# A change to a kernel

A Trainium2 kernel in raw Bass. Each change is traced through the code before it is run; then its result is given, and at the end why.

## The inputs

From the reference program:

~~~python
D_MODEL = 1024
BATCH = 1
SEQ = 256
DEPTH = 1
N_META = 16
NORM_EPS = 1e-6
HG_HEADS = 8
HG_DK = D_MODEL // HG_HEADS
HG_DV = D_MODEL // HG_HEADS
HG_WIDTH = HG_HEADS * HG_DK
HG_CHUNK = 16
MLA_HEADS = 8
QK_NOPE = 128
QK_ROPE = 64
V_HEAD = 128
Q_LORA = 256
KV_LORA = 256
ROPE_THETA = 10000.0
ATTN_BLOCK = 128
FFN_HIDDEN = ((8 * D_MODEL + 3 * 256 - 1) // (3 * 256)) * 256
IN_SIZES = (HG_WIDTH, HG_WIDTH, HG_WIDTH, HG_WIDTH,
            Q_LORA, KV_LORA, QK_ROPE,
            D_MODEL, D_MODEL)
IN_COLS = sum(IN_SIZES)
DEPTH_2 = 2
D_MIX = D_MODEL
D_CONV = D_MIX // 2
CONV_WIDTH = 31
N_HEADS = 8
HEAD_DIM = 64
D_ATTN = N_HEADS * HEAD_DIM
N_IDX_HEADS = 8
IDX_DIM = 64
TOPK_MAX = 256
Q_BLOCK = 64
POS_BLOCK = 128
LN_EPS = 1e-5
IDX_SCALE = IDX_DIM ** -0.5
IDX_W_SCALE = N_IDX_HEADS ** -0.5
DEEPNORM_ALPHA = (2.0 * DEPTH_2) ** 0.25
DEEPNORM_BETA = (8.0 * DEPTH_2) ** -0.25
D_IN = sum(IN_SIZES_2)
_drawn_inputs = setup_inputs
def setup_inputs(seed=0):
    out = dict(first_inputs(seed))
    for name, value in second_inputs(seed + 1).items():
        if name != "x":
            out[name + "_2"] = value
    return out
def setup_inputs(seed=0):
    import zlib
    import numpy as np
    out = dict(_drawn_inputs(seed))
    spreads = {}
    factors = {'b_gate': 6.228,
     'lb_logits': 2.87,
     'q_a_norm_g': 4.014,
     'kv_a_norm_g': 3.595,
     'ffn_post_g': 2.691,
     'conv_b_2': 8.0,
     'conv_ln_g_2': 8.0,
     'conv_ln_b_2': 8.0,
     'post_ln_g_2': 3.706,
     'post_ln_b_2': 4.009}
    for name, (base, spread) in spreads.items():
        noise = np.random.default_rng([zlib.crc32(name.encode()), seed]).standard_normal(out[name].shape)
        drawn = base * np.exp(spread * noise) if base else spread * noise
        out[name] = __import__('jax').numpy.asarray(drawn.astype(out[name].dtype))
    for name, factor in factors.items():
        out[name] = (out[name] * factor).astype(out[name].dtype)
    return out
~~~

## The kernel

This version passes the check below. Parts that the changes do not touch are left out, as marked.

~~~python
from contextlib import ExitStack
import numpy as np
import concourse.bass as bass
from concourse import mybir
F32 = mybir.dt.float32
F32R = mybir.dt.float32r
U32 = mybir.dt.uint32
ALU = mybir.AluOpType
ACT = mybir.ActivationFunctionType
P = 128
META = 16
SEQ = 256
L = META + SEQ
D = 1024
DC = D // P
HEADS = 8
EPS_RMS = 1e-6
EPS_LN = 1e-5
NEG = -3.0e38
# ... lines 20 to 32 left out
HD = 64
TOPK = min(256, L // 4)
ROUNDS = -(-TOPK // 8)
IDX_SCALE = float(HD) ** -0.5
# ... lines 37 to 41 left out
CONST = {}
# ... lines 43 to 48 left out
def shape_constants():
    c = np.zeros((P, N_CONST), np.float32)
    def put(name, a):
        at, n = CONST[name]
# ... lines 53 to 71 left out
    for name, first, rows in (("causal_m", 0, META), ("causal_0", META, P), ("causal_1", META + P, P)):
# ... lines 73 to 76 left out
VEC_LIST = [("mix_pre_g", 8), ("mix_post_g", 8), ("ffn_pre_g", 8), ("ffn_post_g", 8), ("b_gate", 16),
# ... lines 78 to 126 left out
def part(name, c):
    return f"{name}{c // 2}", c % 2
# ... lines 129 to 134 left out
TAPS_AT_GATE = {1: 18, 2: 23}
# ... lines 136 to 141 left out
ORDER = [(n, i) for n, k in (("c0", 2), ("c1", 2), ("kpe", 1)) for i in range(k)]
# ... lines 143 to 168 left out
CHUNK = {c: i for i, c in enumerate(ORDER)}
# ... lines 170 to 179 left out
BANK = [_g % 2 for _g in range(len(ORDER))]
# ... lines 181 to 183 left out
PS_AT = [0] * len(ORDER)
# ... lines 185 to 206 left out
def bass_blocks(nc, a, out):
    ctx = ExitStack()
    with ctx:
        def sb(name, shape, dt=F32):
            return ctx.enter_context(nc.sbuf_tensor(name, shape, dt))
        sems = {}
        def sem(name):
            if name not in sems:
                sems[name] = ctx.enter_context(nc.semaphore(name))
            return sems[name]
# ... lines 217 to 249 left out
        PS = ctx.enter_context(nc.psum_tensor("PS", [P, 8, 512], F32))
        def cst(name, rows=P):
            at, n = CONST[name]
            return const[0:rows, at:at + n]
        ident, rotm, cosT, sinT = cst("ident"), cst("rot"), cst("cos"), cst("sin")
# ... lines 255 to 292 left out
        kiT, kir, qiT, qir = z(L), z(2, L), z(4, L), z(4, L)
# ... lines 294 to 297 left out
        k2r = z(HEADS, L)
        q2, k2 = z(4, L), z(4, L)
        assert z.at <= 10752, z.at
        z = Zone(zoneB)
        q2r = z(4, L)
# ... lines 303 to 305 left out
        relu = z(2, L)
        score = z(2, L)
        rope2_a = z(2, L)
        sel = z(2, L)
# ... lines 310 to 329 left out
        def piece_views(i):
            name, m = PIECES[i]
            width, row, col, rows, n = pieces(name)[m]
            src = slot(name)[:, row * width:(row + rows) * width].rearrange("p (k n) -> p k n", n=width)[:, :, col:col + n]
            return (src,) + tuple(w[:, i % PAIRS, 0:n * rows].rearrange("p (k n) -> p k n", n=n) for w in (w_hi, w_lo))
        def out_of_psum(eng, name, m=0):
            by, count = OUT[CHUNK[name, m]]
            eng.wait_ge(sem(by), count)
        def tap_weight(l, j, c):
            return cols[:, TAP_COL[l] + CC * j + c:TAP_COL[l] + CC * j + c + 1]
        Q_TILES = [(META, P, META + P), (META + P, P, L)]
# ... lines 341 to 345 left out
        CAUSAL = {0: "causal_m", META: "causal_0", META + P: "causal_1"}
        block = ctx.enter_context(nc.Block())
        @block.sync
        def _(sp):
# ... lines 350 to 352 left out
            def free(name):
                before = PREV[name]
                if before in MLA_USED:
                    sp.wait_ge(sem("chunk_done"), CHUNK[MLA_USED[before]] + 1)
                elif before is not None:
                    sp.wait_ge(sem("w_lo"), SPLIT[before, len(pieces(before)) - 1] + 1)
            def full(name, ins):
                ins.then_inc(sem(f"slot{SLOT[name]}_full"), 16)
# ... lines 361 to 374 left out
            def load_twice(name, w, n, cols_):
                free(name)
                dst = slot(name)[:, 0:DC * (n + 64)].rearrange("p (k n) -> p k n", k=DC)
# ... lines 378 to 413 left out
        def _(pe):
# ... lines 415 to 419 left out
            def done(ins):
                ins.then_inc(sem("chunk_done"), 1)
# ... lines 422 to 434 left out
            def chunk(name, m, x, t0=0, ready=None, free=None):
# ... lines 436 to 444 left out
                rows = hi_w.shape[2]
# ... lines 446 to 546 left out
            def rope(tag, i, src, bank):
                if i >= 2:
                    pe.wait_ge(sem(f"{tag}_roped"), i - 1)
                rows, n = src.shape
                mm(PS[0:rows, bank + i % 2, 0:n], rotm[0:rows, 0:rows], src, start=True, stop=True)\
                    .then_inc(sem(f"{tag}_rope"), 1)
# ... lines 553 to 565 left out
            def attention_step(i, tag, steps, s_mm, o_mm, p_buf, pt_buf, probs, lag, o_banks):
                n = len(steps)
                if i < n:
                    if i >= 2:
                        pe.wait_ge(sem(f"{tag}_masked"), i - 1)
                    s_mm(steps[i], PS[:, 2 + i % 2, :]).then_inc(sem(f"{tag}_scores"), 1)
                j = i - lag
                if 0 <= j < n:
                    h, q0, nq, nk = steps[j]
# ... lines 575 to 582 left out
                if 0 <= j < n:
                    h, q0, nq, nk = steps[j]
# ... lines 585 to 592 left out
            def mla_scores(step, b):
                h, q0, nq, nk = step
# ... lines 595 to 683 left out
            def ffo_chunk(c):
# ... lines 685 to 689 left out
                for q in range(4):
# ... lines 691 to 693 left out
                    for i in range(hi_w.shape[1]):
# ... lines 695 to 697 left out
                        last = three(PS[:, BANK[g], PS_AT[g]:PS_AT[g] + SEQ], hi_w[:, i, :], lo_w[:, i, :], hid_hi[:, k, :], hid_lo[:, k, :],
# ... lines 699 to 703 left out
            for l in range(DEPTH2):
                T = f"L{l}"
                q_from = 0 if l == 0 else META
                n_q = L - q_from
# ... lines 708 to 710 left out
                chunk(f"{T}kw", 0, X)
                for m in range(5):
                    chunk(*part(f"{T}qi", m) if m < 4 else part(f"{T}q", 0), X, q_from)
                    out_of_psum(pe, *part(f"{T}qi", m - 1) if m else (f"{T}kw", 0))
                    rope("i", 5 * l + m, qiT[:, m - 1, q_from:L] if m else kiT[0:HD, :], 4)
                    if m == 0:
                        g = CHUNK[f"{T}kw", 1]
                        bank_free(g)
                        for t in range(2):
                            last = nc.tensor.transpose(PS[:, BANK[g], 8 * t:8 * t + 8],
                                                       kiT[HD:HD + HEADS, META + t * P:META + (t + 1) * P],
                                                       ident[HD:HD + HEADS, HD:HD + HEADS])
                        done(last)
                chunk(*part(f"{T}q", 1), X, q_from)
                pe.wait_ge(sem("i_roped"), 5 * (l + 1))
                out_of_psum(pe, *part(f"{T}a", 0))
                pe.wait_ge(sem("ki_twin"), 16 * (l + 1))
                pe.wait_ge(sem("pads"), l + 1)
                for s in range(16):
                    t, h = divmod(s, HEADS)
# ... lines 731 to 736 stand in the diff
                        n, m = IDX_FILL[s // 2]
                        chunk(*part(f"{T}{n}", m), X, q_from if n == "q" else 0)
                for i, (n, m) in enumerate(ROPE_FILL):
                    chunk(*part(f"{T}{n}", m), X, 0 if n == "v" else q_from)
                    if i == 0:
                        pe.wait_ge(sem("score"), 16 * (l + 1))
                    out_of_psum(pe, *part(f"{T}{'q' if i < 4 else 'k'}", i % 4))
                    rope("q", 8 * l + i, q2[:, i, q_from:L] if i < 4 else k2[:, i - 4, :], 4)
                out_of_psum(pe, *part(f"{T}v", 3))
                for x, (t0, n) in enumerate(KEY_CHUNKS):
                    g = CHUNK[f"{T}vt", x]
                    bank_free(g)
                    for c in range(4):
                        last = nc.tensor.transpose(PS[0:n, BANK[g], c * P:(c + 1) * P], vT2[:, c, t0:t0 + n], ident)
                    done(last)
                def dsa_attention(i):
# ... lines 753 to 760 stand in the diff
                        else:
                            pe.wait_ge(sem("meta_q"), HEADS)
                            for h in range(HEADS):
                                last = mm(b, meta_q[:, h // 2, :], k2r[:, h, 0:META], start=(h == 0), stop=(h == HEADS - 1))
                        last.then_inc(sem(f"{A}_scores"), 1)
                    j = i - DSA_LAG
                    if 0 <= j < DSA_N[l]:
                        t, h, width, _, _ = dsa_step(j)
                        if j < DSA_TILES:
                            pe.wait_ge(sem(f"{A}_exp"), j + 1)
                        else:
                            pe.wait_ge(sem("meta_p"), 1)
                        if j >= 2:
                            pe.wait_ge(sem(f"{A}_pt_out"), j - 1)
                        p, b = at2_p[:, j % (DSA_LAG + 1), :], PS[:, 4 + j % 2, :]
                        if j < DSA_TILES:
                            for k0 in range(0, width, P):
                                last = nc.tensor.transpose(b[:, k0:k0 + P], p[:, k0:k0 + P], ident)
                        else:
                            last = nc.tensor.transpose(b[0:META, 0:P], p[:, 0:META], ident)
                        last.then_inc(sem(f"{A}_pt"), 1)
                    j = i - DSA_LAG - 1
                    if 0 <= j < DSA_TILES:
                        t, h, width, _, _ = dsa_step(j)
                        pe.wait_ge(sem(f"{A}_pt_out"), j + 1)
                        if j == HEADS:
                            pe.wait_ge(sem("att_o_out"), 2 * l + 1)
                        for k0 in range(0, width, P):
# ... lines 789 to 795 stand in the diff
                    dsa_attention(s)
                    if s == CLN_STEP[l]:
                        pe.wait_ge(sem("acc_out"), 2 * l + 2)
                        pe.wait_ge(sem("first_taps"), CC)
                        for c in range(CC):
                            last = mm(PS[:, 7, 0:n_q], mean_of(CONV_C), acc[:, c, q_from:L], start=(c == 0),
                                      stop=(c == CC - 1))
                        last.then_inc(sem(f"{T}cln_mean"), 1)
                    if s == CLN_STEP[l] + 3:
                        for c in range(CC):
                            pe.wait_ge(sem(f"sq_{T}cln"), c + 1)
                            last = mm(PS[:, 7, 0:n_q], mean_of(CONV_C), cln_sq[:, c, 0:n_q], start=(c == 0),
# ... lines 808 to 814 left out
                for c in range(4):
                    if l == 0:
                        for h in (2 * c, 2 * c + 1):
                            r = slice(h % 2 * HD, h % 2 * HD + HD)
                            mm(PS[r, TURN_BANKS[c], 0:META], v2[0:META, 0, h * HD:(h + 1) * HD],
# ... lines 820 to 837 left out
            for half in range(2):
                pe.wait_ge(sem("h_post"), DC * (DEPTH2 - 1) + 4 * half + 4)
                for t in range(2):
                    g = CHUNK["out", 2 * half + t]
                    bank_free(g)
                    for c in range(4):
                        last = nc.tensor.transpose(PS[:, BANK[g], c * P:(c + 1) * P],
# ... lines 845 to 847 left out
        def _(pool):
            sub = nc.gpsimd.tensor_tensor
            def lo_piece(i):
                src, hi_w, lo_w = piece_views(i)
# ... lines 852 to 855 left out
                sub(lo_w, src, hi_w, ALU.subtract).then_inc(sem("w_lo"), 1)
# ... lines 857 to 859 left out
            def lo_x(tag, c, dst, src, hi_):
                pool.wait_ge(sem(f"hi_{tag}"), c + 1)
                sub(dst, src, hi_, ALU.subtract).then_inc(sem(f"lo_{tag}"), 1)
            def first_taps(l, c):
# ... lines 864 to 871 left out
                sub(taps, windows, w.to_broadcast([P, META, TAPS]), ALU.mult).then_inc(sem("first_tap"), 1)
# ... lines 873 to 885 left out
            pool.wait_ge(sem("chunk_done"), CHUNK["start", DC + 1] + 1)
# ... lines 887 to 942 left out
        def _(act):
            af = nc.scalar.activation
            def take(name, m, dst, f=ACT.Copy, rows=P, c0=0, n=L, view=None, count=True, ahead=True, **kw):
                g = CHUNK[name, m]
                act.wait_ge(sem("chunk_done"), g + 1)
                src = PS[0:rows, BANK[g], PS_AT[g] + c0:PS_AT[g] + c0 + n]
                ins = af(dst, view(src) if view else src, f, **kw)
                if count:
                    ins.then_inc(sem("chunk_out"), 1)
                    if g in ENDS and ahead:
                        round_piece(ENDS[g] + PAIRS)
            def round_after(name, m):
                g = CHUNK[name, m]
                act.wait_ge(sem("chunk_done"), g + 1)
                round_piece(ENDS[g] + PAIRS)
            def round_piece(i):
                if i < len(PIECES):
                    src, hi_w, _ = piece_views(i)
                    w_ready(act, PIECES[i][0])
                    af(hi_w, src, ACT.Copy).then_inc(sem("w_hi"), 1)
# ... lines 963 to 965 left out
            def split(tag, c, dst, src, ready):
                act.wait_ge(*ready)
                af(dst, src, ACT.Copy).then_inc(sem(f"hi_{tag}"), 1)
            def squares(tag, c, src, wait, n, added=False):
# ... lines 970 to 972 left out
                af(sq[:, c % 2, 0:n], src, ACT.Square).then_inc(sem(f"sq_{tag}"), 1)
            def std(tag, sums, bank, eps, dst, guard=None):
# ... lines 975 to 978 left out
                af(dst, PS[:, bank, 0:dst.shape[1]], ACT.Sqrt, bias=eps).then_inc(sem(f"std_{tag}"), 1)
# ... lines 980 to 990 left out
            af(x_rs, x_sums, ACT.Sqrt, scale=1.0 / D, bias=eps_rms).then_inc(sem("x_std"), 1)
            act.wait_ge(sem("x_inv"), 1)
            for half in range(2):
                cols_ = slice(512 * half, 512 * half + 512)
                af(x_nrm[:, 0, cols_], x_tok[:, 0, cols_], ACT.Copy, scale=x_rs[:, 0:1]).then_inc(sem(f"x_nrm{half}"), 1)
            act.wait_ge(sem("cols_in"), 16)
            for c in range(DC):
                act.wait_ge(sem("x_turned"), c + 1)
                af(x_hi[:, c, :], PS[:, 4 + c % 4, 0:L], ACT.Copy, scale=vec("mix_pre_g", c)).then_inc(sem("hi_pre"), 1)
# ... lines 1000 to 1041 left out
            def attention_step(i, tag, steps, s_buf, p_buf, pt_buf, r_buf, o_of, lag, late):
                n = len(steps)
                def exp():
                    h, q0, nq, nk = steps[i]
                    act.wait_ge(sem(f"{tag}_masked"), i + 1)
# ... lines 1047 to 1054 left out
                if 0 <= j < n:
                    h, q0, nq, nk = steps[j]
# ... lines 1057 to 1060 left out
                    af(pt_buf[:, j % 2, 0:width], PS[:, 4 + j % 2, 0:width], ACT.Copy).then_inc(sem(f"{tag}_pt_out"), 1)
                j = i - lag - 1
                if 0 <= j < n:
                    h, q0, nq, nk = steps[j]
                    act.wait_ge(sem(f"{tag}_o"), j + 1)
                    dst = o_of(h, q0, nq)
# ... lines 1067 to 1070 left out
                    else:
                        af(dst, PS[:, 6 + j % 2, 0:nq], ACT.Copy).then_inc(sem(f"{tag}_o_out"), 1)
                if i < n and late:
                    exp()
                if i < n and not late:
                    h, q0, nq, nk = steps[i]
                    act.wait_ge(sem(f"{tag}_inv"), i + 1)
                    af(p_buf[0:nq, i % (lag + 1), 0:nk], p_buf[0:nq, i % (lag + 1), 0:nk], ACT.Copy,
                       scale=r_buf[0:nq, i % 8, 1:2]).then_inc(sem(f"{tag}_probs"), 1)
# ... lines 1080 to 1112 left out
            for h in range(HEADS):
                act.wait_ge(sem("mla_o_out"), 2 * h + 2)
                af(x_hi[:, h, META:L], o_mla[:, h, :], ACT.Copy).then_inc(sem("hi_mla"), 1)
            warm(ACT.Sqrt)
            for h in range(HEADS):
                g = CHUNK["o", h]
                act.wait_ge(sem("chunk_done"), g + 1)
                af(o_sq[:, h, :], PS[:, BANK[g], 0:SEQ], ACT.Square).then_inc(sem("sq_hg"), 1)
# ... lines 1121 to 1135 left out
            for c in range(DC):
                g = CHUNK[part("mix", c)]
                squares("post", c, PS[:, BANK[g], PS_AT[g]:PS_AT[g] + SEQ],
                        lambda: act.wait_ge(sem("chunk_done"), g + 1), SEQ, added=True)
                round_piece(ENDS[g] + PAIRS)
            std("post", DC - 1, 2, eps_rms, nrm[:, 0, 0:SEQ])
            for c in range(DC):
                act.wait_ge(sem("h_mid"), c + 1)
                if c % 2:
                    af(u_t[:, c // 2, 0:SEQ], hT[:, c, META:L], ACT.Copy, scale=vec("ffn_pre_g", c))
                af(x_hi[:, c, META:L], hT[:, c, META:L], ACT.Copy, scale=vec("ffn_pre_g", c)).then_inc(sem("hi_fpre"), 1)
# ... lines 1147 to 1161 left out
            for c in range(DC):
# ... lines 1163 to 1166 left out
                squares("fpost", c, PS[:, BANK[g], PS_AT[g]:PS_AT[g] + SEQ],
                        lambda: act.wait_ge(sem("chunk_done"), g + 1), SEQ, added=True)
                round_piece(SPLIT[f"ffo{2 * c + 1}", 1] + PAIRS)
            std("fpost", DC - 1, 2, eps_rms, nrm[:, 0, 0:SEQ])
            for c in range(DC):
                split("L0h", c, x_hi[:, c, :], hT[:, c, :], (sem("h_ready"), c + 1))
            for l in range(DEPTH2):
                T = f"L{l}"
                q_from = 0 if l == 0 else META
                n_q = L - q_from
                def take_acc(pair):
                    act.wait_ge(sem(f"{T}tap"), 2 * TAPS * (pair + 1))
                    af(acc[:, 2 * pair:2 * pair + 2, META:L], PS[:, 6 + pair, :].rearrange("p (c t) -> p c t", c=2),
                       ACT.Copy).then_inc(sem("acc_out"), 1)
                for half in range(2):
                    for c in (2 * half, 2 * half + 1):
# ... lines 1183 to 1192 stand in the diff
                        act.wait_ge(sem("pads"), l + 1)
                        act.dma_start(kir[HD:P, 1, :], kir[0:HD, 0, :]).then_inc(sem("ki_twin"), 16)
                def take_proj(n, m):
                    dst = dict(q=q2[:, m, q_from:L], k=k2[:, m, :], v=vT2[:, m, :], zc=szc[:, m, q_from:L],
                               za=sza[:, m, q_from:L])[n]
                    take(*part(f"{T}{n}", m), dst, n=L if n in ("k", "v") else n_q)
                for n, m in IDX_FIRST:
                    take_proj(n, m)
                for s in range(16):
                    t, h = divmod(s, HEADS)
                    nk = Q_TILES[t][2]
# ... lines 1204 to 1217 stand in the diff
                            r = slice(h % 2 * HD, h % 2 * HD + HD)
                            af(meta_q[r, h // 2, h * META:(h + 1) * META], q2r[r, h // 2, 0:META], ACT.Copy)\
                                .then_inc(sem("meta_q"), 1)
                for x, (t0, n) in enumerate(KEY_CHUNKS):
                    take(f"{T}vt", x, v2[0:n, x, :], rows=n, n=512)
                def dsa_attention(i):
                    A = f"{T}att"
                    j = i - DSA_LAG
                    if 0 <= j < DSA_N[l]:
                        width = dsa_step(j)[2]
                        act.wait_ge(sem(f"{A}_pt"), j + 1)
                        if j >= DSA_TILES:
                            af(meta_pt[0:META, :], PS[0:META, 4 + j % 2, 0:P], ACT.Copy).then_inc(sem(f"{A}_pt_out"), 1)
                        else:
                            if j >= 2:
                                act.wait_ge(sem(f"{A}_o"), j - 1)
                            af(at2_pt[:, j % 2, 0:width], PS[:, 4 + j % 2, 0:width], ACT.Copy).then_inc(sem(f"{A}_pt_out"), 1)
                    if i < DSA_N[l]:
                        nk = dsa_step(i)[4]
                        act.wait_ge(sem(f"{A}_masked"), i + 1)
                        if i > DSA_LAG:
                            act.wait_ge(sem(f"{A}_pt"), i - DSA_LAG)
                        af(at2_p[:, i % (DSA_LAG + 1), 0:nk], at2_s[:, i % 2, 0:nk], ACT.Exp, scale=-1.0,
                           bias=at2_min[:, i:i + 1], accum_out=at2_sum[:, i:i + 1]).then_inc(sem(f"{A}_exp"), 1)
                for s in range(DSA_N[l] + DSA_LAG + 1):
                    dsa_attention(s)
                    if s == DSA_N[l] + DSA_LAG:
                        out_of_psum(act, *part(f"{T}za", 2))
                        af(szc[:, :, q_from:L], szc[:, :, q_from:L], ACT.Silu).then_inc(sem("z_gates"), 1)
                        for c in range(CC):
                            act.wait_ge(sem(f"{T}cln_scaled"), c + 1)
                            af(ycat[:, c, q_from:L], acc[:, c, q_from:L], ACT.Silu, scale=vec("conv_ln_g_2", 4 * l + c),
                               bias=vec("conv_ln_b_2", 4 * l + c)).then_inc(sem("c_silu"), 1)
                        af(sza[:, 0:3, q_from:L], sza[:, 0:3, q_from:L], ACT.Silu).then_inc(sem("z_gates"), 1)
                    for n, m in z_chunks(l, s):
                        last = (n, m) == ("za", 3)
                        take(*part(f"{T}{n}", m), (szc if n == "zc" else sza)[:, m, q_from:L],
                             ACT.Silu if last else ACT.Copy, n=n_q, ahead=not last)
                    if s == CLN_STEP[l] - 1:
                        take_acc(1)
                    if s == CLN_STEP[l] + 2:
                        for c in range(CC):
                            act.wait_ge(sem(f"{T}cln_centred"), c + 1)
                            af(cln_sq[:, c, 0:n_q], acc[:, c, q_from:L], ACT.Square).then_inc(sem(f"sq_{T}cln"), 1)
                    if s == CLN_STEP[l] + 4:
                        std(f"{T}cln", 1, 7, eps_ln, nrm[:, 0, 0:n_q])
                act.wait_ge(sem("chunk_done"), CHUNK[f"{T}za1", 1] + 1)
# ... lines 1265 to 1274 left out
                af(sq[:, 0, 0:n_q], PS[:, 5, 0:n_q], ACT.Square).then_inc(sem("pln_m2"), 1)
                round_after(*part(f"{T}wo", DC - 1))
                act.wait_ge(sem("pln_z"), pln(l, "var"))
                af(sq[:, 1, 0:n_q], sq[:, 1, 0:n_q], ACT.Sqrt, bias=eps_ln).then_inc(sem("std_pln"), 1)
# ... lines 1279 to 1288 left out
        def _(dve):
            v = nc.vector
            order = [0]
            def link(ins):
                order[0] += 1
                ins.then_inc(sem("dve_order"), 1)
                dve.wait_ge(sem("dve_order"), order[0])
# ... lines 1296 to 1303 left out
            v.tensor_tensor_reduce(out=x_nrm[:, 1, :], in0=x, in1=x, scale=1.0, scalar=0.0, op0=ALU.mult,
                                   op1=ALU.add, accum_out=x_sums[:, 1:2]).then_inc(sem("x_sums"), 1)
# ... lines 1306 to 1310 left out
            for half in range(2):
                cols_ = slice(512 * half, 512 * half + 512)
                for t, rows, x in ((1, P, x_tok[:, 1, cols_]), (2, META, m_tok[0:META, 0, cols_])):
                    v.tensor_scalar(x_nrm[0:rows, t, cols_], x, x_rs[0:rows, t:t + 1], None, ALU.mult)\
                        .then_inc(sem(f"x_nrm{half}"), 1)
            for i in range(BY_DVE):
                src, hi_w, _ = piece_views(i)
                w_ready(dve, PIECES[i][0])
                v.tensor_copy(hi_w, src).then_inc(sem("first_w_hi"), 1)
            dve.wait_ge(sem("cols_in"), 16)
            for c in range(DC):
                dve.wait_ge(sem("hi_pre"), c + 1)
                v.scalar_tensor_tensor(out=x_lo[:, c, :], in0=PS[:, 4 + c % 4, 0:L], scalar=vec("mix_pre_g", c),
                                       in1=x_hi[:, c, :], op0=ALU.mult, op1=ALU.subtract).then_inc(sem("lo_pre"), 1)
            l0 = cols[:, VEC["lb_logits"]:VEC["lb_logits"] + 8]
            l1 = cols[:, VEC["lb_logits"] + 8:VEC["lb_logits"] + 16]
            link(v.tensor_tensor(lb_m, l0, l1, ALU.max))
            v.tensor_tensor(lb_e0, l0, lb_m, ALU.subtract).then_inc(sem("lb_shift"), 1)
            v.tensor_tensor(lb_e1, l1, lb_m, ALU.subtract).then_inc(sem("lb_shift"), 1)
            def rstd(tag, count, buf):
                dve.wait_ge(sem(f"std_{tag}"), count)
                link(v.reciprocal(buf, buf))
            def add_squares(tag, total=nrm[:, 0, 0:SEQ], square=lambda c: sq[:, c % 2, 0:SEQ]):
                for c in range(1, DC - 1):
# ... lines 1335 to 1337 left out
                    v.tensor_tensor(total, total if c > 1 else square(0), square(c), ALU.add).then_inc(sem(f"sum_{tag}"), 1)
            def split(tag, dst, src):
                v.tensor_copy(dst, src).then_inc(sem(f"hi_{tag}"), 1)
            for tag, b, first, name in (("cq", 0, 0, "q_a_norm_g"), ("ckv", 1, 2, "kv_a_norm_g")):
                rstd(tag, 1, nrm[:, b, :])
                for c in range(2):
                    v.scalar_tensor_tensor(out=c_nrm[:, first + c, :], in0=c_raw[:, first + c, :],
                                           scalar=vec(name, c), in1=nrm[:, b, :],
                                           op0=ALU.mult, op1=ALU.mult).then_inc(sem("c_nrm"), 1)
            def rope(tag, i, src, dsts, t0, n, ta, bank):
                rows = src.shape[0]
                rot_, cos_ = PS[0:rows, bank + i % 2, 0:n], ta[0:rows, i % 2, 0:n]
                v.tensor_tensor(cos_, src, cosT[0:rows, t0:t0 + n], ALU.mult)
                dve.wait_ge(sem(f"{tag}_rope"), i + 1)
                v.tensor_tensor(rot_, rot_, sinT[0:rows, t0:t0 + n], ALU.mult).then_inc(sem(f"{tag}_rope_out"), 1)
                dve.wait_ge(sem(f"{tag}_rope_out"), i + 1)
                at = 0
# ... lines 1355 to 1360 stand in the diff
            out_of_psum(dve, "wqb", 11)
            for i in range(4):
                rope("mla", i, qpe[:, i, :], [qpe[:, i, :]], META, SEQ, rope_a, 6)
            dve.wait_ge(sem("mla_pads"), 1)
            rope("mla", 4, kpe, [kpr[0:HD, 0, :], kpr[HD:P, 1, :]], 0, L, rope_a, 6)
            def attention_step(i, tag, steps, scale, mask_of, s_buf, r_buf, lag):
                if i < len(steps):
                    h, q0, nq, nk = steps[i]
                    dve.wait_ge(sem(f"{tag}_scores"), i + 1)
                    if i >= 2:
                        dve.wait_ge(sem(f"{tag}_exp"), i - 1)
                    v.tensor_tensor_reduce(out=s_buf[0:nq, i % 2, 0:nk], in0=PS[0:nq, 2 + i % 2, 0:nk],
                                           in1=mask_of(q0, nq, nk), scale=-scale, scalar=BIG,
                                           op0=ALU.add, op1=ALU.min,
                                           accum_out=r_buf[0:nq, i % 8, 0:1]).then_inc(sem(f"{tag}_masked"), 1)
# ... lines 1376 to 1381 left out
            link(v.tensor_tensor(lb_m, lb_e0, lb_e1, ALU.add))
            link(v.reciprocal(lb_m, lb_m))
            link(v.tensor_tensor(lb, lb_e0, lb_m, ALU.mult))
            link(v.tensor_scalar(oml, lb, -1.0, 1.0, ALU.mult, ALU.add))
            def forget(h):
                v.tensor_scalar(hf[:, h, :], hf[:, h, :], oml[:, h:h + 1], lb[:, h:h + 1], ALU.mult, ALU.add)\
                    .then_inc(sem("f_ready"), 1)
            for s in range(MLA_N):
                attention_step(s, "mla", MLA_STEPS, MLA_SCALE, lambda q0, nq, nk: cst(CAUSAL[q0])[0:nq, :], att_s, att_r, 0)
# ... lines 1391 to 1394 left out
            for half in range(2):
# ... lines 1396 to 1399 left out
                s = slice(1088 * half, 1088 * half + 1088)
                v.tensor_scalar(flat["k"][:, s], flat["f"][:, s], -1.0, 1.0, ALU.mult, ALU.add)\
                    .then_inc(sem("level_ready"), 1)
            dve.wait_ge(sem("mla_o"), MLA_N)
            out_of_psum(dve, "vT", HEADS - 1)
            lvl = cst("level").rearrange("p (l n) -> p l n", n=P)
            blocks = [flat["f"]]
            at = 0
            for lv in range(4):
                n = HEADS * L >> (lv + 1)
                blocks.append(tree[:, at:at + n])
                at += n
# ... lines 1412 to 1414 left out
            for lv in range(LEVELS + 1):
                for half in range(2):
                    for b in range(2):
                        i = 4 * lv + 2 * half + b
                        dve.wait_ge(sem("level_done"), i + 1)
                        dst = scoresT[:, 8 * half + 4 * b:8 * half + 4 * b + 4, :]
                        src = PS[:, 2 + 2 * half + b, :].rearrange("p (j n) -> p j n", n=P)
                        m = lvl[:, lv:lv + 1, :].to_broadcast([P, 4, P])
                        if lv == 0:
                            v.tensor_tensor(dst, src, m, ALU.mult).then_inc(sem("level_masked"), 1)
                        else:
                            v.copy_predicated(dst, m.bitcast(U32), src).then_inc(sem("level_masked"), 1)
# ... lines 1427 to 1457 left out
                    v.tensor_tensor(k_lo, k_lo, hi_, ALU.mult).then_inc(sem("level_ready"), 1)
            for h in range(HEADS):
                g = CHUNK["S", h]
                dve.wait_ge(sem("chunk_done"), g + 1)
                link(v.tensor_copy(S1[:, h, :], PS[:, BANK[g], 0:P]))
                v.scalar_tensor_tensor(out=S2[:, h, :], in0=S1[:, h, :], scalar=t128[:, h, 0:1],
                                       in1=PS[:, BANK[g], P:2 * P], op0=ALU.mult, op1=ALU.add).then_inc(sem("state"), 1)
# ... lines 1465 to 1468 left out
            for pair in range(HEADS // 2):
                rstd("hg", pair + 1, PS[:, 2 + pair, :])
                rs = PS[:, 2 + pair, :].rearrange("p (a b) -> p a b", a=2)
                for h in (0, 1):
                    ins = v.scalar_tensor_tensor(out=rs[:, h, :], in0=o_h[:, 2 * pair + h, :], scalar=vec("hg_norm_g", 0),
# ... lines 1474 to 1482 left out
            dve.wait_ge(sem("chunk_done"), CHUNK["mlo3", 1] + 1)
            for c in range(DC):
                g = CHUNK[part("hgo", c)]
                dve.wait_ge(sem("chunk_done"), g + 1)
                y = PS[:, BANK[g], 0:SEQ]
                link(v.tensor_tensor(y, y, gates[:, c, :], ALU.mult))
                v.tensor_tensor(ya[:, c, :], y, y_mla[:, c, :], ALU.add).then_inc(sem("gated"), 1)
            add_squares("post")
            rstd("post", 1, nrm[:, 0, 0:SEQ])
            def add_normed(name, gain, by, then=None):
                for c in range(DC + 1):
                    if c < DC:
# ... lines 1495 to 1497 left out
                        v.scalar_tensor_tensor(out=y, in0=y, scalar=vec(gain, c), in1=nrm[:, 0, 0:SEQ],
                                               op0=ALU.mult, op1=ALU.mult).then_inc(sem("dve_order"), 1)
                    if c:
                        g = CHUNK[name(c - 1)]
                        y = PS[:, BANK[g], PS_AT[g]:PS_AT[g] + SEQ]
                        dve.wait_ge(sem("dve_order"), order[0] - (c < DC))
                        v.tensor_tensor(hT[:, c - 1, META:L], hT[:, c - 1, META:L], y, ALU.add).then_inc(sem(by), 1)
# ... lines 1505 to 1517 left out
            def scaled(j, up_):
                g = CHUNK[ffi_chunk(j, up_)]
                y = PS[:, BANK[g], 0:SEQ]
                dve.wait_ge(sem("chunk_done"), g + 1)
                return y, v.tensor_tensor(y, y, nrm[:, 1, 0:SEQ], ALU.mult)
            for j in range(0, FC, 2):
                for i in (j, j + 1):
                    scaled(i, 0)[1].then_inc(sem("f_gate"), 1)
                for i in (j, j + 1):
                    y, ins = scaled(i, 1)
                    link(ins)
                    out_of_psum(dve, *ffi_chunk(i, 0))
                    v.tensor_tensor(hid[:, i % 4, :], hid[:, i % 4, :], y, ALU.mult).then_inc(sem("gated"), 1)
# ... lines 1531 to 1534 left out
            link(v.tensor_copy(hT[:, :, 0:META], meta_rows[:, :].rearrange("p (c t) -> p c t", c=DC)))
            add_normed(lambda c: ("ffo", c), "ffn_post_g", "h_ready")
            v.memset(upad[:, :, 0:TAPS - 1], 0.0)
            v.memset(top8[:, :, :], NEG)
            for l in range(DEPTH2):
                T = f"L{l}"
                q_from = 0 if l == 0 else META
                n_all = L - q_from
                def taps(first, last):
                    for i in range(first, last):
                        pair, j, c = i // (2 * TAPS), i % (2 * TAPS) // 2, i // (2 * TAPS) * 2 + i % 2
                        w, total = tap_weight(l, j, c), PS[:, 6 + pair, i % 2 * SEQ:i % 2 * SEQ + SEQ]
                        if j == 0:
                            ins = v.tensor_scalar(total, upad[:, c, META:L], w, vec("conv_b_2", 4 * l + c), ALU.mult, ALU.add)
                        else:
                            dve.wait_ge(sem(f"{T}tap"), i - 1)
                            ins = v.scalar_tensor_tensor(out=total, in0=upad[:, c, META + j:j + L], scalar=w, in1=total,
                                                         op0=ALU.mult, op1=ALU.add)
                        ins.then_inc(sem(f"{T}tap"), 1)
                def gate_u(c):
                    out_of_psum(dve, *part(f"{T}g", c))
                    g = CHUNK[part(f"{T}a", c)]
                    dve.wait_ge(sem("chunk_done"), g + 1)
                    v.tensor_tensor(upad[:, c, TAPS - 1:TAPS - 1 + L], PS[:, BANK[g], 0:L], gsig[:, c, :], ALU.mult)\
                        .then_inc(sem("gated"), 1)
                    dve.wait_ge(sem("gated"), OUT[g][1])
                at = 0
                for c in range(CC):
                    gate_u(c)
                    if c in TAPS_AT_GATE:
                        taps(at, TAPS_AT_GATE[c])
                        at = TAPS_AT_GATE[c]
                for i in range(5):
# ... lines 1568 to 1579 stand in the diff
                    dve.wait_ge(sem("relu"), 16 * l + s + 1)
# ... lines 1581 to 1594 stand in the diff
                    for t in range(2):
                        nk = Q_TILES[t][2]
                        dve.wait_ge(sem("top"), 4 * (ROUNDS * l + r) + 2)
                        if r == ROUNDS - 1 and TOPK % 8:
                            link(v.memset(top8[:, t, TOPK % 8:8], NEG))
# ... lines 1600 to 1617 stand in the diff
                        v.tensor_tensor(src(c), src(c), PS[:, bank_, 0:n_all], ALU.subtract).then_inc(sem(f"{tag}_centred"), 1)
                def scale(tag, count, src):
                    rstd(tag, 1, nrm[:, 0, 0:n_all])
                    dve.wait_ge(sem(f"sq_{tag}"), count)
                    for c in range(count):
                        v.tensor_tensor(src(c), src(c), nrm[:, 0, 0:n_all], ALU.mult).then_inc(sem(f"{tag}_scaled"), 1)
                def normed(t):
                    link(v.reciprocal(at2_sum[:, HEADS * t:HEADS * t + HEADS], at2_sum[:, HEADS * t:HEADS * t + HEADS]))
                    dve.wait_ge(sem(f"{T}att_o"), HEADS * t + HEADS)
                    inv = at2_sum[:, HEADS * t:HEADS * t + HEADS].rearrange("p (h o) -> p h o", o=1)
                    v.tensor_tensor(o_tok[:, t, :].rearrange("p (h d) -> p h d", h=HEADS),
                                    PS[:, 6, :].rearrange("p (h d) -> p h d", h=HEADS),
                                    inv.to_broadcast([P, HEADS, HD]), ALU.mult).then_inc(sem("att_o_out"), 1)
                for s in range(DSA_N[l] + DSA_LAG + 1):
                    A = f"{T}att"
                    if s < DSA_N[l]:
                        t, h, _, _, nk = dsa_step(s)
                        dve.wait_ge(sem(f"{A}_scores"), s + 1)
                        if s >= 2:
                            dve.wait_ge(sem(f"{A}_exp"), s - 1)
                        v.tensor_tensor_reduce(out=at2_s[:, s % 2, 0:nk], in0=PS[:, 2 + s % 2, 0:nk],
# ... lines 1639 to 1644 stand in the diff
                            last = DSA_TILES
                            p = at2_p[:, last % (DSA_LAG + 1), 0:META]
                            link(v.reciprocal(at2_sum[:, last:last + 1], at2_sum[:, last:last + 1]))
                            v.tensor_scalar(p, p, at2_sum[:, last:last + 1], None, ALU.mult).then_inc(sem("meta_p"), 1)
                    if s in (HEADS + DSA_LAG, DSA_TILES + DSA_LAG):
                        dve.wait_ge(sem(f"{A}_exp"), s - DSA_LAG)
                        normed(s // HEADS - 1)
                    if s < CLN_STEP[l]:
                        a_, b_ = (at + x * (CC * TAPS - at) // CLN_STEP[l] for x in (s, s + 1))
                        taps(a_, b_)
                    if s == CLN_STEP[l] + 1:
                        centre(f"{T}cln", CC, lambda c: acc[:, c, q_from:L], 7)
                    if s == CLN_STEP[l] + 5:
                        scale(f"{T}cln", CC, lambda c: acc[:, c, q_from:L])
                dve.wait_ge(sem("z_gates"), 2 * l + 1)
                for c in range(CC):
                    dve.wait_ge(sem("c_silu"), CC * l + c + 1)
                    v.tensor_tensor(ycat[:, c, q_from:L], ycat[:, c, q_from:L], szc[:, c, q_from:L], ALU.mult)\
                        .then_inc(sem("y"), 1)
                dve.wait_ge(sem("z_gates"), 2 * l + 2)
                out_of_psum(dve, *part(f"{T}za", 3))
                for c in range(CC):
                    dve.wait_ge(sem("o_turned"), 4 * l + c + 1)
                    v.tensor_tensor(ycat[:, CC + c, q_from:L], PS[:, TURN_BANKS[c], q_from:L], sza[:, c, q_from:L],
                                    ALU.mult).then_inc(sem("y"), 1)
                n = n_all
                z = [zT[:, c, q_from:L] for c in range(DC)]
                h = [hT[:, c, q_from:L] for c in range(DC)]
                y = [PS[:, BANK[CHUNK[part(f"{T}wo", c)]], 0:n] for c in range(DC)]
# ... lines 1674 to 1677 left out
                def step(name, ins):
                    steps.append(name)
                    ins.then_inc(sem("pln_z"), 1)
                def residual(c):
                    step(f"h{c}", v.scalar_tensor_tensor(out=z[c], in0=h[c], scalar=ALPHA, in1=shift,
                                                         op0=ALU.mult, op1=ALU.subtract))
                def shifted(c):
                    dve.wait_ge(sem("chunk_done"), CHUNK[part(f"{T}wo", c)] + 1)
                    after(f"h{c}")
                    step(f"z{c}", v.tensor_tensor(z[c], z[c], y[c], ALU.add))
                steps = []
                dve.wait_ge(sem("chunk_done"), CHUNK[part(f"{T}wo", 0)] + 1)
                step("z0", v.scalar_tensor_tensor(out=z[0], in0=h[0], scalar=ALPHA, in1=y[0], op0=ALU.mult, op1=ALU.add))
# ... lines 1691 to 1732 left out
def columns_of(inputs):
    rows = [np.asarray(inputs[name]).reshape(-1, P) for name, _ in VEC_LIST]
# ... lines 1735 to 1751 left out
~~~

## The check

Each version is built for the chip and then run in the instruction-level simulator with its race detector on. The run must end, and the outputs must be finite and agree with the reference within bounds. A version can fail by a data race, a semaphore race, a deadlock, NaN or inf, wrong values, a read of memory that it has not written, or a refusal by the build. The simulator fills memory that was never written with NaN and refuses most reads of bytes that still belong to an earlier tile. The race detector takes semaphore waits and drains, with what follows from them, as order. Queue order serves between TensorE's matmuls and transposes, except in the row-tile case below; on another engine it does not order a compute instruction's write after an earlier compute instruction's read, whatever the distance. It also counts as data races, when nothing orders them, two engines on one PSUM bank and 32-partition quadrant, reads included; two matmuls from different row tiles of one tiling mode into one bank and quadrant; and two Pool instructions in which different Q7 cores both read or both write the same 16 partitions, the cores being counted from each operand's start partition. A wait on an engine's compute instruction covers its earlier compute instructions. Most reads of SBUF or PSUM bytes last written under another tensor's name are refused, padding included.

## Change 1, to the kernel above

~~~diff
--- before.py
+++ after.py
@@ -731,6 +731,8 @@
                     q0, nq, nk = Q_TILES[t]
                     if s >= 2:
                         pe.wait_ge(sem("relu"), 16 * l + s - 1)
+                    if s % HEADS == 2:
+                        pe.wait_ge(sem("score"), 16 * l + s - 1)
                     mm(PS[:, 2 + s % 2, 0:nk], qir[:, h // 2, q0:q0 + nq], kir[:, h % 2, 0:nk], start=True, stop=True)\
                         .then_inc(sem("idx"), 1)
                     if s % 2:
@@ -753,8 +755,10 @@
                     A = f"{T}att"
                     if i < DSA_N[l]:
                         t, h, _, q0, nk = dsa_step(i)
-                        if i >= 2:
-                            pe.wait_ge(sem(f"{A}_masked"), i - 1)
+                        if i:
+                            pe.wait_ge(sem(f"{A}_masked"), max(i - 1, 1))
+                        if i < HEADS:
+                            pe.wait_ge(sem("q_roped"), 8 * l + 5 + i // 2)
                         b = PS[:, 2 + i % 2, 0:nk]
                         if i < DSA_TILES:
                             last = mm(b, q2r[:, h // 2, q0:q0 + P], k2r[:, h, 0:nk], start=True, stop=True)
@@ -789,7 +793,7 @@
                             last = mm(PS[:, 6, h * HD:(h + 1) * HD], at2_pt[:, j % 2, k0:k0 + P],
                                       v2[:, k0 // P, h * HD:(h + 1) * HD], start=(k0 == 0), stop=(k0 == width - P))
                         last.then_inc(sem(f"{A}_o"), 1)
-                pe.wait_ge(sem("q_roped"), 8 * (l + 1))
+                pe.wait_ge(sem("q_roped"), 8 * l + 7)
                 out_of_psum(pe, f"{T}vt", 2)
                 pe.wait_ge(sem("acc_out"), 2 * l + 1)
                 for s in range(DSA_N[l] + DSA_LAG + 1):
@@ -1183,10 +1187,28 @@
                         take(*part(f"{T}g", c), gsig[:, c, :], ACT.Sigmoid)
                     for c in (2 * half, 2 * half + 1):
                         round_after(*part(f"{T}a", c))
+                def beside(i, src):
+                    rows, n = src.shape
+                    af(PS[0:rows, 2 + i % 2, 0:n], src, ACT.Copy).then_inc(sem("beside"), 1)
+                def beside_chunk(i, name, m, n, rows=P):
+                    g = CHUNK[name, m]
+                    act.wait_ge(sem("chunk_done"), g + 1)
+                    if i < 2:
+                        out_of_psum(act, *part(f"{T}a", 0))
+                    else:
+                        act.wait_ge(sem("i_roped"), 5 * l + i - 1)
+                    beside(5 * l + i, PS[0:rows, BANK[g], 0:n])
+                def beside_q(i):
+                    if i >= 2:
+                        act.wait_ge(sem("q_roped"), 8 * l + i - 1)
+                    beside(i, q2[:, i, q_from:L] if i < 4 else k2[:, i - 4, :])
+                beside_chunk(0, f"{T}kw", 0, L, rows=HD)
                 take(f"{T}kw", 0, kiT[0:HD + HEADS, :], rows=HD + HEADS)
+                beside_chunk(1, *part(f"{T}qi", 0), n_q)
                 take(*part(f"{T}qi", 0), qiT[:, 0, q_from:L], n=n_q)
                 take(f"{T}kw", 1, idx_w, n=16, view=lambda s: s.rearrange("p (t n) -> p t n", t=2), scale=IDX_W_SCALE)
                 for i in range(1, 4):
+                    beside_chunk(1 + i, *part(f"{T}qi", i), n_q)
                     take(*part(f"{T}qi", i), qiT[:, i, q_from:L], n=n_q)
                     if i == 1:
                         act.wait_ge(sem("i_roped"), 5 * l + 1)
@@ -1204,14 +1226,21 @@
                     act.wait_ge(sem("idx"), 16 * l + s + 1)
                     if s >= 2:
                         act.wait_ge(sem("score"), 16 * l + s - 1)
-                    af(relu[:, s % 2, 0:nk], PS[:, 2 + s % 2, 0:nk], ACT.Relu, scale=IDX_SCALE)\
+                    b = PS[:, 2 + s % 2, 0:nk]
+                    af(relu[:, s % 2, 0:nk] if h else b, b, ACT.Relu, scale=IDX_SCALE)\
                         .then_inc(sem("relu"), 1)
                     if s % 2:
                         take_proj(*IDX_FILL[s // 2])
                     if s == 7:
                         take_acc(0)
+                out_of_psum(act, *part(f"{T}k", 3))
+                act.wait_ge(sem("relu"), 16 * (l + 1))
+                for i in range(2):
+                    beside_q(i)
                 for i, (n, m) in enumerate(ROPE_FILL):
                     take_proj(n, m)
+                    if i < 6:
+                        beside_q(i + 2)
                     if i >= 4 and l == 0:
                         act.wait_ge(sem("q_roped"), i - 3)
                         for h in (2 * (i - 4), 2 * (i - 4) + 1):
@@ -1355,6 +1384,21 @@
                 for dst in dsts:
                     r = slice(at, at + dst.shape[0])
                     ins = v.tensor_tensor(dst, ta[r, i % 2, 0:n], PS[r, bank + i % 2, 0:n], ALU.add)
+                    at += dst.shape[0]
+                ins.then_inc(sem(f"{tag}_roped"), 1)
+            def rope_cos(i, j, rows, t0, n):
+                dve.wait_ge(sem("beside"), j + 1)
+                v.tensor_tensor(rope2_a[0:rows, i % 2, 0:n], PS[0:rows, 2 + i % 2, 0:n], cosT[0:rows, t0:t0 + n], ALU.mult)
+            def rope_sin(tag, i, k, dsts, t0, n):
+                rows = sum(dst.shape[0] for dst in dsts)
+                rot_ = PS[0:rows, 4 + i % 2, 0:n]
+                dve.wait_ge(sem(f"{tag}_rope"), k + 1)
+                v.tensor_tensor(rot_, rot_, sinT[0:rows, t0:t0 + n], ALU.mult).then_inc(sem(f"{tag}_rope_out"), 1)
+                dve.wait_ge(sem(f"{tag}_rope_out"), k + 1)
+                at = 0
+                for dst in dsts:
+                    r = slice(at, at + dst.shape[0])
+                    ins = v.tensor_tensor(dst, rope2_a[r, i % 2, 0:n], PS[r, 4 + i % 2, 0:n], ALU.add)
                     at += dst.shape[0]
                 ins.then_inc(sem(f"{tag}_roped"), 1)
             dve.wait_ge(sem("late_in"), 48)
@@ -1568,12 +1612,12 @@
                     taps(at, TAPS_AT_ROPE[i])
                     at = TAPS_AT_ROPE[i]
                     if i == 0:
-                        out_of_psum(dve, f"{T}kw", 0)
                         dve.wait_ge(sem("pads"), l + 1)
-                        rope("i", 5 * l, kiT[0:HD, :], [kir[0:HD, 0, :]], 0, L, rope2_a, 4)
+                        rope_cos(5 * l, 13 * l, HD, 0, L)
+                        rope_sin("i", 5 * l, 5 * l, [kir[0:HD, 0, :]], 0, L)
                     else:
-                        out_of_psum(dve, *part(f"{T}qi", i - 1))
-                        rope("i", 5 * l + i, qiT[:, i - 1, q_from:L], [qir[:, i - 1, q_from:L]], q_from, n_all, rope2_a, 4)
+                        rope_cos(5 * l + i, 13 * l + i, P, q_from, n_all)
+                        rope_sin("i", 5 * l + i, 5 * l + i, [qir[:, i - 1, q_from:L]], q_from, n_all)
                 for s in range(16):
                     t, h = divmod(s, HEADS)
                     q0, nq, nk = Q_TILES[t]
@@ -1581,14 +1625,14 @@
                     if s:
                         dve.wait_ge(sem("score"), 16 * l + s)
                     total = PS[:, 4 + t, 0:nk]
-                    v.scalar_tensor_tensor(out=total if h < HEADS - 1 else score[:, t, 0:nk], in0=relu[:, s % 2, 0:nk],
+                    v.scalar_tensor_tensor(out=total if h < HEADS - 1 else score[:, t, 0:nk], in0=relu[:, s % 2, 0:nk] if h else PS[:, 2 + s % 2, 0:nk],
                                            scalar=idx_w[:, t, h:h + 1], in1=cst(CAUSAL[q0]) if h == 0 else total,
                                            op0=ALU.mult, op1=ALU.add).then_inc(sem("score"), 1)
                     if s in TAPS_AT_IDX:
                         taps(at, TAPS_AT_IDX[s])
                         at = TAPS_AT_IDX[s]
                 dve.wait_ge(sem("score"), 16 * (l + 1))
-                for r in range(ROUNDS):
+                def top_round(r):
                     for t in range(2):
                         nk = Q_TILES[t][2]
                         v.max(top8[:, t, :], score[:, t, 0:nk]).then_inc(sem("top"), 1)
@@ -1600,18 +1644,26 @@
                         v.match_replace(score[:, t, 0:nk], in_to_replace=top8[:, t, :], in_values=score[:, t, 0:nk],
                                         imm_value=NEG).then_inc(sem("top"), 1)
                     dve.wait_ge(sem("top"), 4 * (ROUNDS * l + r) + 4)
-                    if r < 8:
-                        m = r % 4
-                        out_of_psum(dve, *part(f"{T}{'q' if r < 4 else 'k'}", m))
-                        if r < 4:
-                            rope("q", 8 * l + r, q2[:, m, q_from:L], [q2r[:, m, q_from:L]], q_from, n_all, rope2_a, 4)
-                        else:
-                            rope("q", 8 * l + r, k2[:, m, :], [k2r[0:HD, 2 * m, :], k2r[HD:P, 2 * m + 1, :]],
-                                 0, L, rope2_a, 4)
-                for t in range(2):
+                def q_cos(i):
+                    rope_cos(i, 13 * l + 5 + i, P, *((q_from, n_all) if i < 4 else (0, L)))
+                def q_sin(i):
+                    m = i % 4
+                    if i < 4:
+                        rope_sin("q", i, 8 * l + i, [q2r[:, m, q_from:L]], q_from, n_all)
+                    else:
+                        rope_sin("q", i, 8 * l + i, [k2r[0:HD, 2 * m, :], k2r[HD:P, 2 * m + 1, :]], 0, L)
+                def selected(t):
                     q0, nq, nk = Q_TILES[t]
-                    link(v.tensor_scalar(sel[:, t, 0:nk], score[:, t, 0:nk], NEG, NEG, ALU.not_equal, ALU.mult))
-                    link(v.tensor_tensor(sel[:, t, 0:nk], sel[:, t, 0:nk], cst(CAUSAL[q0]), ALU.min))
+                    b = PS[:, 4 + t, 0:nk]
+                    link(v.tensor_scalar(b, score[:, t, 0:nk], NEG, NEG, ALU.not_equal, ALU.mult))
+                    link(v.tensor_tensor(sel[:, t, 0:nk], b, cst(CAUSAL[q0]), ALU.min))
+                for r in range(ROUNDS):
+                    top_round(r)
+                    if r:
+                        q_cos(r - 1)
+                        if r < ROUNDS - 1:
+                            q_sin(r - 1)
+                selected(0)
                 def centre(tag, count, src, bank_):
                     dve.wait_ge(sem(f"{tag}_mean"), 1)
                     for c in range(count):
@@ -1639,6 +1691,9 @@
                                                in1=sel[:, t, 0:nk] if s < DSA_TILES else cst("causal_m"),
                                                scale=-ATT_SCALE, scalar=BIG, op0=ALU.add, op1=ALU.min,
                                                accum_out=at2_min[:, s:s + 1]).then_inc(sem(f"{A}_masked"), 1)
+                    if s == 0:
+                        q_sin(ROUNDS - 2)
+                        selected(1)
                     if s == DSA_N[0]:
                         dve.wait_ge(sem(f"{A}_exp"), DSA_N[l])
                         if l == 0:
~~~

### Trace

1. Hunks in the diff's order.
- PE index loop: extra wait on `score` at s%8==2; banks 2/3.
- PE `dsa_attention`: `masked` wait now from i=1, new `q_roped` wait for i<8; banks 2/3, k2r.
- PE before attention: `q_roped` wait falls from 8(l+1) to 8l+7.
- ACT: `beside`, `beside_chunk`, `beside_q` copy rope sources into PSUM banks 2/3; new semaphore `beside`.
- ACT index loop: relu in place in PSUM at h=0; then `beside_q(0..7)` around ROPE_FILL.
- DVE: `rope_cos` (banks 2/3 to rope2_a) and `rope_sin` (banks 4/5).
- DVE index ropes use them; head 0 of the score reads PSUM.
- DVE top-k: `top_round`, `q_cos`, `q_sin`, `selected(t)` with scratch in bank 4+t.
- DVE attention s=0: `q_sin(ROUNDS - 2)` and `selected(1)`.

2. Constants. L=272, TOPK=min(256,68)=68, ROUNDS=9. `beside` gets 5+8=13 increments per layer. Index `rope_cos` waits for 13l+i+1, and `q_cos` for 13l+5+i+1. The counts agree. Parity: `beside(5*l + i)` and `rope_cos(5*l+i)` both take bank 2+(5l+i)%2. The q side uses i%2, and PE's bank 4+(8l+i)%2 equals 4+i%2.

3. PE index loop. At s=0 and s=8 the relu result stays in bank 2, read by DVE at the same s. PE rewrites bank 2 at s=2 and s=10. The wait `16*l + s - 1` is 16l+1 and 16l+9, exactly the increments of steps 0 and 8. PE step 0 waits for `i_roped` 5(l+1), which covers every cos read and every beside write. Closed. DVE's operation at h=0 has in0 in PSUM and in1 the causal constant in SBUF, so only one tensor input is in PSUM. That meets the rule in the Trainium skill's "PSUM — Partial Sum Buffer".

4. `beside_chunk` on ACT. It waits for `chunk_done`, then for i<2 for chunk a0, whose consumer is DVE's `gate_u(0)`. That lies after DVE's earlier reads of banks 2/3. PE's earlier writes are covered by `chunk_done`. For i=2 it waits for `i_roped` 5l+1, that is rope 0, the previous reader of that bank; i=4 waits for 5l+3, rope 2. Does this deadlock? PE issues rope 0 after `take` of kw0, which precedes beside 2. PE issues rope 2 after qi1 is taken, which precedes beside 4. No cycle. The copy omits PS_AT; its settings are left out. `gate_u` and the kw1 transposes likewise address these banks from column 0, but that does not prove kw or qi.

5. ACT q copies. `out_of_psum(act, k 3)` waits for the taking of k3. IDX_FILL's definition is left out, but PE's start columns (`0 if n == "v" else q_from`) leave no k for ROPE_FILL, so k3 is already taken. `relu` 16(l+1) covers ACT's reads of banks 2/3, and the `score` wait at s=10 covers DVE's PSUM read at s=8. `beside_q(2)` waits for 8l+1, `beside_q(7)` for 8l+6, each the rope two before. PE rope i stands behind chunk i, which ACT has taken before it issues beside i+2, and DVE needs only beside i and rope i. No cycle.

6. `rope_cos` / `rope_sin` on rope2_a. Does cos(i) overwrite a slot still read by add(i-2)? Sin(i-1) waits for its own `rope_out` increment, whose multiply follows add(i-2) on DVE; that wait covers the add. For q_cos(7), q_sin(6) at r=7 supplies it for add(5). Within a sin, the same wait covers the cos write before the adds. Closed.

7. PE attention. Score 0 writes bank 2 after `q_roped` 8l+7, so cos(6) has read it. Score 1 writes bank 3 after `masked` 1; DVE issues that after q_cos(7), the last reader of bank 3. Head h needs k2r from rope 4+h//2, count 8l+5+h//2, as waited, taking the first eight steps as heads 0 to 7 (`dsa_step` is left out). Count 8l+8 comes after the first masking, which needs only score 0. No deadlock.

8. `selected(0)`: bank 4. Rounds r=1..7 issue q_sin(0..6); r=8 issues only q_cos(7). The last DVE read of bank 4 is add(6) at r=7. Top round 8 follows with waits on DVE's later `top` increments, which cover that add. PE's rope 7 uses bank 5. PE's transpose into bank 4 waits for `exp` 1, behind `masked` 1 and both links. Closed.

9. `selected(1)`: bank 5. At s=0 DVE issues, after masking:
`q_sin(ROUNDS - 2)` = q_sin(7), then `selected(1)`. In `rope_sin`, rot_ is `PS[0:128, 5, 0:272]`. The multiply is waited for through `rope_out`. Then two adds read `PS[0:64, 5, 0:272]` and `PS[64:128, 5, 0:272]` into k2r heads 6 and 7, the second with `.then_inc(sem("q_roped"), 1)`. The function ends there. `selected(1)` begins with `b = PS[:, 4 + t, 0:nk]`, i.e. bank 5, columns 0..271, and `link(v.tensor_scalar(b, ...))` writes it.

10. Is there a wait between those reads and that write? `link` is `ins.then_inc(...)` followed by `dve.wait_ge(...)`: its wait stands after the tensor_scalar is issued. The previous DVE wait is for `rope_out` 8l+8, raised by the multiply before the adds, so it covers neither add. No DVE wait on `q_roped` exists in the printed block. Score was completed long before, so its use brings no wait either. PE's waits on `q_roped` do not hold DVE back. The adds read, and the tensor_scalar writes, the same bytes of bank 5 with only DVE queue order between them. The check states that queue order on an engine other than TensorE does not order a write after an earlier read.

11. Contrast with step 8: bank 4 had a full top round with waits in between, whereas bank 5 has none. This happens for l=0 on every schedule, as both instructions are always issued back to back. The second operation of `selected(1)`, reading b, is linked; sel tile 1 is first used at a later attention step, after that link. PE's transpose into bank 5 waits for `exp` 2, behind `masked` 2, after `selected(1)`. These add no fault.

12. Weighing. The waits on banks 2/3, rope2_a and the semaphore counts hold, no cycle appears, and the values would be right if DVE ran in order. The one certain fault is the unordered read then write of bank 5 on DVE between the last adds of `q_sin(7)` and the first instruction of `selected(1)` in layer 0. The forecast is a data race reported there.

Verdict before the run: it fails with a data race (chance of passing: 6 in 100).

### Result

The version failed with a data race.

~~~text
RaceCondition: Single-core race (core 0)
WRITE(PS) without proper synchronization with prior op READ(PS) which is DVE instruction #593, but this WRITE is only synchronized with DVE instructions through #592.
Prior Instruction I-11475 : DVE TensorTensor wait:S[q_rope_out]>=8 out=[dt.float32@zoneA_set+8024:[[10752, 64], [1, 272]]] in=[dt.float32@zoneB_set+6160:[[13440, 64], [1, 272]], dt.float32@PS_set+2560:[[4096, 64], [1, 272]]] op=AluOpType.add 
Current Instruction I-11477 : DVE TensorScalarPtr out=[dt.float32@PS_set+2560:[[4096, 128], [1, 272]]] in=[dt.float32@zoneB_set+5616:[[13440, 128], [1, 272]], -300000000000000000000000000000000000000, -300000000000000000000000000000000000000] op0=AluOpType.not_equal reverse0=False op1=AluOpType.mult reverse1=False apply_transpose=False is_tensor_scalar_addr=False is_scalar_tensor_tensor=False is_tensor_tensor_scan=False negate_second_output=False  update:S[dve_order]++1
~~~

## Trying a fix

Step 10 found this: I-11475 is the first add of `q_sin(7)`, waiting for `q_rope_out` 8 and reading `PS_set+2560`, bank 5; I-11477 is `selected(1)`'s `tensor_scalar`. DVE is covered through #592, not #593. A wait on the second add's `q_roped` increment must stand between.

~~~diff
--- before.py
+++ after.py
@@ -1694,4 +1694,5 @@
                     if s == 0:
                         q_sin(ROUNDS - 2)
+                        dve.wait_ge(sem("q_roped"), 8 * (l + 1))
                         selected(1)
                     if s == DSA_N[0]:
~~~

Each layer makes eight `q_roped` increments; number 8(l+1) comes from the second add of `q_sin(7)`. Waiting for it covers both bank 5 reads, and the add depends only on work already issued, so no cycle forms. Later increments follow this wait on DVE. The remaining risk is a hidden fault: `score` and `rope2_a` are now read after the first masking, and where `at2_s` and `at2_p` lie is left out. Steps 3 to 8 found the rest ordered. Chance of passing: 84 in 100.

The patched version passed the check.

The pass confirms that one wait on the second add's `q_roped` increment orders both bank 5 reads before the scratch write, and no hidden fault appeared in the simulator; the patched version was not run on a chip. The patch cures the fault for the check and keeps the whole change. It takes nothing back. The try says that this very wait "must stand between"; that is stricter than the rule, since a wait before the write on an increment of any DVE compute instruction issued after the adds would cover them too. `selected(0)` needs no mending, since top round 8 stands before it.

## Why change 1 failed

The deciding rule comes from the check: on an engine other than TensorE, queue order does not order a write after an earlier read. Before the change, `sel` was computed without PSUM scratch, and the last top round, with its waits, stood between rope 7 and that code.

A chip is likely unharmed (not run). By the model in the Trainium skill's "VectorE: DVE Perf Modes", a Vector instruction whose SBUF input starts in another quadrant than the last SBUF read is held until all earlier Vector instructions finish. The second add reads `rope2_a` from partition 64 and the `tensor_scalar` reads `score` from partition 0, so it is held.

On a chip. Only the checker objects to this; by the code and the pages no harm to the result on a chip follows (not run).

The trace in hindsight. The forecast was right. Step 10 decided it: the last DVE wait before the write "covers neither add". Step 9 named bank 5 and both adds; the pair reported is the first add with the `tensor_scalar`. Step 4 left `PS_AT` for kw and qi open, step 5 inferred from PE's start columns that IDX_FILL holds the k chunks, and step 7 assumed `dsa_step`'s head order. The patched version keeps all of that code, so its pass settles those doubts for the simulator.

To carry over. When an engine other than TensorE writes bytes that it read earlier, check that a wait or an explicit drain which covers the last read stands before the write. The wait may be on the read's own increment, on one of a later compute instruction of that engine, or on something that follows from these. A wait placed after the write, or on an instruction before the read, such as the helper's multiply here, does not cover it.
